# Gated delta-rule layer followed by rotary and mixed attention layers in fp32

A Trainium2 kernel in raw Bass, and a series of changes to it. Each change is traced through the code, then its result is given.

The program records instructions in five `Queue` objects, one per engine, and plays them in one block. `Queue.do` increments a semaphore per instruction and, unless `chain=False`, first waits for that queue's own previous instruction. Phase A walks eight head pairs `j`: six `invert` lanes build triangular inverses in slots 0 to 5 on PSUM banks 0 to 5, then `scan` runs interleaved with `project` and `project_z`, and each pair's result is stored to one row of `D["scratch"]`. Later phases load all rows into `yT`, apply the output product, and run attention heads through `rows`, three lanes at a time, with a `pv` product per head. Buffers share words of one arena and the eight PSUM banks are reused, so tokens, among them those held in `prev`, `bank_free`, `lane_last`, `t_pt` and `everything()`, order each reuse.

## The inputs

The reference program's inputs, by name, type and shape:

~~~text
x: float32 [1, 512, 1024]
c: float32 [1, 1024]
ctx: float32 [1, 256, 1024]
c_ctx: float32 [1024]
norm_g: float32 [2, 1024]
ada_w: float32 [2, 1024, 3072]
ada_b: float32 [2, 3072]
dn_w_in: float32 [1, 1024, 6208]
dn_conv_w: float32 [1, 5, 4096]
dn_a_log: float32 [1, 2, 16]
dn_dt_bias: float32 [1, 2, 16]
dn_o_norm_g: float32 [1, 128]
dn_w_out: float32 [1, 2048, 1024]
att_w_in: float32 [1, 1024, 2560]
att_q_norm_g: float32 [1, 128]
att_k_norm_g: float32 [1, 128]
att_w_out: float32 [1, 1024, 1024]
final_norm_g: float32 [1024]
mem_2: float32 [1, 256, 1024]
positions_2: int32 [1, 512]
g_pre_mix_2: float32 [1, 1024]
w_in_2: float32 [1, 1024, 8864]
b_gate_2: float32 [1, 3072]
mla_q_norm_2: float32 [1, 384]
w_uq_2: float32 [1, 384, 768]
mla_kv_norm_2: float32 [1, 256]
w_ukv_2: float32 [1, 256, 1024]
g_mem_2: float32 [1, 1024]
w_mem_kv_2: float32 [1, 1024, 1024]
w_br_mla_2: float32 [1, 512, 1024]
w_br_dil_2: float32 [1, 512, 1024]
w_br_mem_2: float32 [1, 512, 1024]
w_o_2: float32 [1, 1024, 1024]
g_post_mix_2: float32 [1, 1024]
g_pre_ffn_2: float32 [1, 1024]
w_ffn_up_2: float32 [1, 1024, 5632]
conv_w_2: float32 [1, 3, 5632]
conv_b_2: float32 [1, 5632]
w_ffn_down_2: float32 [1, 2816, 1024]
g_post_ffn_2: float32 [1, 1024]
~~~

## The kernel

This version passes the check below. Parts that the changes do not touch are left out, as marked.

~~~python
import math
from contextlib import ExitStack
import numpy as np
import concourse.bass as bass
from concourse import mybir
F32 = mybir.dt.float32
I32 = mybir.dt.int32
ALU = mybir.AluOpType
ACT = mybir.ActivationFunctionType
AX = mybir.AxisListType.X
MUL, ADD, SUB = ALU.mult, ALU.add, ALU.subtract
LN_SET = "natural_log_exp_and_others"
T_ALL, T_CTX, T_LAT = 768, 256, 512
EPS = 1e-6
class Queue:
    def __init__(self, new_sem, name):
        self.new_sem, self.name, self.part = new_sem, name, 0
        self.ops, self.met = [], {}
        self.sem, self.count = new_sem(name + "0"), 0
        self.last = None
    def wait(self, *toks):
        for tok in toks:
            if tok is None:
                continue
            if isinstance(tok, list):
                self.wait(*tok)
                continue
            sem, value = tok
            if self.met.get(id(sem), 0) < value:
                self.met[id(sem)] = value
                self.ops.append(lambda e, s=sem, v=value: e.wait_ge(s, v))
    def do(self, make, *toks, chain=True):
        if self.count >= 30000:
            self.wait(self.last)
            self.part += 1
            self.sem, self.count = self.new_sem(f"{self.name}{self.part}"), 0
        self.wait(*toks)
        if chain:
            self.wait(self.last)
        self.count += 1
        self.ops.append(lambda e, m=make, s=self.sem: m(e).then_inc(s, 1))
        self.last = (self.sem, self.count)
        return self.last
    def quiet(self, make):
        self.ops.append(lambda e, m=make: m(e))
    def dma(self, sem, dst, src, *toks):
        self.wait(*toks)
        sem.count += 16
        self.ops.append(lambda e, d=dst, s=src, h=sem.sem: e.dma_start(d, s).then_inc(h, 16))
        return (sem.sem, sem.count)
    def play(self, e):
        for op in self.ops:
            op(e)
class _Dma:
    def __init__(self, sem):
        self.sem, self.count = sem, 0
def bc(ap, axis, shape):
    return ap.unsqueeze(axis).to_broadcast(shape)
CONST = {}
NCONST = 0
# ... lines 61 to 68 left out
    def put(name, value):
        a[:, slice(*CONST[name])] = value
# ... lines 71 to 99 left out
def axial_tables():
    t = np.arange(512)
    row, col = (t // 64).astype(np.float32), (t % 64).astype(np.float32)
    inv = np.float32(10000.0) ** (-np.arange(0, 64, 2, dtype=np.float32) / np.float32(64))
    ang = np.zeros((128, 512), np.float32)
    for m in range(128):
        ang[m] = (row if m < 64 else col) * inv[m % 32]
    return np.concatenate([np.cos(ang), np.sin(ang)], 1).astype(np.float32)
NEG = -1e30
# ... lines 109 to 113 left out
    def table(slope, dist, valid, dilation):
        out.append(np.where(valid, -slope * (dist * dilation).astype(np.float32), np.float32(NEG)))
# ... lines 116 to 125 left out
VECS = {}
NVEC = 0
# ... lines 128 to 132 left out
def program(nc, D, stop=None):
    ctx = ExitStack()
    with ctx:
        def new_sem(name):
            return ctx.enter_context(nc.semaphore(name))
        WORDS = 53200
        arena = ctx.enter_context(nc.sbuf_tensor("arena", [128, WORDS], F32))
        ps = ctx.enter_context(nc.psum_tensor("ps", [128, 8, 512], F32))
        psf = ps[:, :, :].rearrange("p b n -> p (b n)")
        top = [0]
        def take(n):
            a = top[0]
            top[0] += n
            assert top[0] <= WORDS, top[0]
            return arena[:, a:a + n]
        pe, dve, act, pool, sp = (Queue(new_sem, n) for n in ("pe", "dve", "act", "pool", "sp"))
        def dsem(name):
            return _Dma(new_sem(name))
        def mm(out, lhsT, rhs, start, stop):
            pe.quiet(lambda e: e.matmul(out, lhsT, rhs, start=start, stop=stop))
        def mmt(out, lhsT, rhs, start, stop):
            return pe.do(lambda e: e.matmul(out, lhsT, rhs, start=start, stop=stop), chain=False)
        def tr(out, src, n=128):
            pe.quiet(lambda e: e.transpose(out, src, ident[0:n, 0:n]))
        def trt(out, src, n=128):
            return pe.do(lambda e: e.transpose(out, src, ident[0:n, 0:n]), chain=False)
        def vtt(out, a, b, op, *toks):
            return dve.do(lambda e: e.tensor_tensor(out, a, b, op), *toks)
        def vts(out, a, s1, s2, op0, op1, *toks):
            if op1 is None:
                return dve.do(lambda e: e.tensor_scalar(out, a, s1, s2, op0), *toks)
            return dve.do(lambda e: e.tensor_scalar(out, a, s1, s2, op0, op1), *toks)
        def vstt(out, a, s, b, op0, op1, *toks):
            return dve.do(lambda e: e.scalar_tensor_tensor(out, a, s, b, op0, op1), *toks)
        def vcopy(out, a, *toks):
            return dve.do(lambda e: e.tensor_copy(out, a), *toks)
        def ptt(out, a, b, op, *toks):
            return pool.do(lambda e: e.tensor_tensor(out, a, b, op), *toks)
        def aact(out, a, func, *toks, bias=None, scale=None, accum=None):
            kw = {}
            if bias is not None:
                kw["bias"] = bias
            if scale is not None:
                kw["scale"] = scale
            if accum is not None:
                kw["accum_out"] = accum
            return act.do(lambda e: e.activation(out, a, func, **kw), *toks)
        def acopy(out, a, *toks, scale=None):
            return aact(out, a, ACT.Copy, *toks, scale=scale)
        def table(name):
            act.quiet(lambda e: e.preload_act_table_set(name))
        def finish_block():
            block = ctx.enter_context(nc.Block())
            @block.tensor
            def _(e):
                pe.play(e)
            @block.vector
            def _(e):
                dve.play(e)
            @block.scalar
            def _(e):
                act.play(e)
            @block.gpsimd
            def _(e):
                pool.play(e)
            @block.sync
            def _(e):
                sp.play(e)
        cst = take(NCONST)
        vec = take(NVEC)
        def K(name, a=0, b=None):
            lo, hi = CONST[name]
            return cst[:, lo + a:hi if b is None else lo + b]
        def V(name, a=0, b=None):
            lo, hi = VECS[name]
            return vec[:, lo + a:hi if b is None else lo + b]
# ... lines 209 to 213 left out
        RING, SLOT = 2, 4096
# ... lines 215 to 217 left out
        def wload(*parts):
            i = ring_at[0] % len(ring)
            ring_at[0] += 1
            tok, at = None, 0
            for src in parts:
                n = src.shape[1]
                tok = sp.dma(ring_sem[i], ring[i][:, at:at + n], src, ring_free[i])
                at += n
            return i, ring[i], tok
# ... lines 227 to 267 left out
        def modv(layer, c, v):
            return mod[:, layer * 48 + 2 * c + v:layer * 48 + 2 * c + v + 1]
        def gAv(layer, c, v):
            return gA[:, layer * 16 + 2 * c + v:layer * 16 + 2 * c + v + 1]
        SEGS = [(256, 512, 0), (0, 256, 1)]
        def mean_square(src, n, width, banks, sq, ready, rstd, free, div):
            t = None
            wide = width > 512
            sqt = [None] * len(sq)
            for k in range(n):
                s = sq[k % len(sq)]
                t_sq = aact(s[:, 0:width], src(k), ACT.Square, ready, sqt[k % len(sq)])
                pe.wait(t_sq, free)
                if wide:
                    mm(psf[:, banks * 512:banks * 512 + 512], ones, s[:, 0:512], k == 0, k == n - 1)
# ... lines 283 to 291 left out
        def modulate(layer, out, between=None):
            t_r, _ = mean_square(lambda k: hT[:, k * T_ALL:(k + 1) * T_ALL], 8, T_ALL, 3, sq,
                                 [t_h, t_mod, bank_free[3], bank_free[4]], rstd, None, 1024.0)
            if between:
                between()
            t = None
            for k in range(8):
                o = out[:, k * T_ALL:(k + 1) * T_ALL]
                vtt(o, hT[:, k * T_ALL:(k + 1) * T_ALL], rstd, MUL, t_r, t_mod[layer])
                for a, n, v in SEGS:
                    t = vts(o[:, a:a + n], o[:, a:a + n], gAv(layer, k, v), modv(layer, k, v), MUL, ADD)
            return t
# ... lines 304 to 312 left out
        i, w, t_w = wload(D["w_ab"])
        pe.wait(t_w, t_u)
        for c in range(6):
            for k in range(8):
# ... lines 317 to 345 left out
        def dch(x):
            return x.rearrange("p (c d h) -> p d c h", c=6, d=2)
# ... lines 348 to 355 left out
        def cols(x, c, d, h0, n=2):
            a = c * 32 + d * 16 + h0
            return x[:, a:a + n]
# ... lines 359 to 361 left out
        vN = [take(2 * T_ALL) for _ in range(2)]
        zg_ = [take(2 * T_ALL) for _ in range(2)]
        onorm = take(128)
        t_on = act.dma(s_small, onorm, D["o_norm_g"].partition_broadcast(128), t_small)
        Yf = take(6 * 512)
        PT = take(6 * 512)
        S = take(512)
        mark_r = top[0]
        rr, vn, vd, qs = (take(512) for _ in range(4))
        oF, oB = take(6 * 256), take(6 * 256)
        mark_s = top[0]
        raw = [take(774), take(774)]
        cv = [take(770) for _ in range(4)]
        sqA = take(T_ALL)
        rsA = take(T_ALL)
        top[0] = mark_s
        LANES, RATE = 6, 2
        slots = [[take(512) for _ in range(4)] for _ in range(4)]
        end_l = top[0]
        top[0] = mark_r
        slots += [[take(512) for _ in range(4)] for _ in range(2)]
        top[0] = end_l
        def u4(x):
            return x.rearrange("p (d h s) -> p d h s", d=2, h=2)
        prev = {}
        def project(j, weights):
            par = j % 2
            i, w, t_w = weights
            t_tile = [None]
            wv = w.rearrange("p (k m) -> p k m", k=8)
            for r in raw:
                pool.do(lambda e, r=r: e.memset(r[:, 0:2], 0.0), prev.get("slots"))
                pool.do(lambda e, r=r: e.memset(r[:, 258:260], 0.0))
                t_pad = pool.do(lambda e, r=r: e.memset(r[:, 772:774], 0.0))
            t_c, t_s, t_qk = [None] * 4, [None] * 4, [None] * 2
            dst = [qT[par], kT[par]]
            def tile_(n):
                b = 0
                pe.wait(t_w, bank_free[b], bank_free[b + 1], t_u)
                for k in range(8):
                    mm(ps[:, b, :], wv[:, k, n * 128:n * 128 + 128],
# ... lines 403 to 463 left out
            yield
            pe.wait(t_qk[1], bank_free[0], bank_free[1], prev.get(("kN", par)))
            for c in range(6):
                t = (trt if c == 5 else tr)(ps[:, c // 4, (c % 4) * 128:(c % 4) * 128 + 128],
# ... lines 468 to 501 left out
        def invert(j, c, slot, made, out):
            par = j % 2
            t_qk = made[0]
            T1, KB, AT, X = slots[slot]
            Y = Yf[:, c * 512:c * 512 + 512]
            NB, Q = KB, T1
            b0 = b1 = slot
            h0 = 2 * j
            gsl = gt.rearrange("p (c d h) -> p c d h", c=6, d=2)[:, c, :, h0:h0 + 2]
            t = pool.do(lambda e: e.tensor_tensor(
                u4(X), bc(K("strict").rearrange("p (d s) -> p d s", d=2), 2, [128, 2, 2, 128]),
                bc(gsl, 3, [128, 2, 2, 128]), MUL), t_g, made[0], prev.get("p_done"),
                *([prev.get(x) for x in ("vn", "vd", "qs", "oF")] if slot > 3 else []))
            pe.wait(t, bank_free[b0])
            for u in range(4):
                t = (mmt if u == 3 else mm)(ps[:, b0, u * 128:u * 128 + 128], X[:, u * 128:u * 128 + 128],
                                            K("tri", (u // 2) * 128, (u // 2) * 128 + 128), True, True)
            t_e = aact(T1, ps[:, b0, :], ACT.Exp, t)
            bank_free[b0] = t_e
            yield
            kc, qc = kT[par][:, c * 128:c * 128 + 128], qT[par][:, c * 128:c * 128 + 128]
            pe.wait(t_qk, bank_free[b1])
            mm(ps[:, b1, 0:128], kc, kc, True, True)
            t = mmt(ps[:, b1, 128:256], kc, qc, True, True)
            for u in range(4):
                bcol = cols(beta, c, u // 2, h0 + u % 2, 1)
                t_kb = acopy(KB[:, u * 128:u * 128 + 128], ps[:, b1, 0:128], t, t_small, scale=bcol)
            vtt(u4(T1), u4(T1), bc(K("tri").rearrange("p (d s) -> p d s", d=2), 2, [128, 2, 2, 128]), MUL, t_e)
            t_at = vtt(AT, T1, KB, MUL, t_kb)
            o = PT[:, c * 512:c * 512 + 512].rearrange("p (u s) -> p u s", u=4)
            t_pt = vtt(o, T1.rearrange("p (u s) -> p u s", u=4), bc(ps[:, b1, 128:256], 1, [128, 4, 128]),
                       MUL, prev.get("Yf"))
            bank_free[b1] = t_pt
            yield
            def blocks(lv, *toks):
                m = K("mask", lv * 256, lv * 256 + 256).rearrange("p (d s) -> p d s", d=2)
                return pool.do(lambda e: e.tensor_tensor(u4(NB), u4(AT), bc(m, 2, [128, 2, 2, 128]), MUL),
                               *toks)
            def un(x, u):
                return x[:, u * 128:u * 128 + 128]
            identB = bc(ident, 1, [128, 4, 128])
            def v4(x):
                return x.rearrange("p (u s) -> p u s", u=4)
            t_nb = blocks(1, t_at)
            vtt(u4(Y), u4(AT), bc(K("mask", 0, 256).rearrange("p (d s) -> p d s", d=2), 2, [128, 2, 2, 128]), MUL,
                prev.get("Yf"))
            t_y = vtt(v4(Y), v4(Y), identB, ADD)
            t_x = None
            for lv in range(1, 7):
                pe.wait(t_y, bank_free[b0])
                for u in range(4):
                    t = (trt if u == 3 else tr)(ps[:, b0, u * 128:u * 128 + 128], un(Y, u))
                t_x = acopy(X, ps[:, b0, :], t)
                bank_free[b0] = t_x
                yield
                pe.wait(t_x, t_nb, bank_free[b1])
                for u in range(4):
                    t = (mmt if u == 3 else mm)(ps[:, b1, u * 128:u * 128 + 128], un(NB, u), un(X, u),
                                                True, True)
                t_p = t
                t_q = vtt(v4(Q), ps[:, b1, :].rearrange("p (u s) -> p u s", u=4), identB, ADD, t_p)
                bank_free[b1] = t_q
                if lv < 6:
                    t_nb = blocks(lv + 1, t_p)
                yield
                pe.wait(t_q, bank_free[b0])
                for u in range(4):
                    t = (mmt if u == 3 else mm)(ps[:, b0, u * 128:u * 128 + 128], un(Q, u), un(Y, u),
                                                True, True)
                t_y = acopy(Y, ps[:, b0, :], t)
                bank_free[b0] = t_y
                yield
            prev[("slot", slot)] = [t_y, t]
            out[c] = [t_y, t_pt]
        def scan(j, made, inv, z_made):
            par = j % 2
            t_qk, t_k, t_v, _ = made
            h0 = 2 * j
            zg = zg_[par]
            t_S = pool.do(lambda e: e.memset(S, 0.0), prev.get("S"))
            pe.wait(prev["slots"])
            vv = vN[par].rearrange("p (c h e) -> p c h e", c=6, h=2)
            order = list(zip([0, 1, 2, 3, 4, 5], [1, 0, 5, 4, 3, 2]))
            t_vd = t_su = None
            for step, cc in enumerate(order):
# ... lines 587 to 624 left out
                yield
                pe.wait(t_vd, t_k, bank_free[7])
                for d in range(2):
                    c = cc[d]
# ... lines 629 to 647 left out
                bank_free[6] = prev["qs"] = t
                yield
            prev["S"] = [t_S, t_su]
            prev[("qk", par)] = prev[("kN", par)] = prev[("vN", par)] = [t_su, t_r, t_qs]
            prev["Yf"] = [t_o]
            t_sum = t
            t = vtt(oF, oF, oB, ADD)
            t = aact(oB, oF, ACT.Square, t)
            o3 = oF.rearrange("p (c e) -> p c e", e=128)
            t = dve.do(lambda e: e.tensor_reduce(rr[:, 0:12], oB.rearrange("p (c e) -> p c e", e=128), AX, ADD),
                       t)
            aact(rr[:, 0:12], rr[:, 0:12], ACT.Ln, t, bias=eps, scale=1.0 / 128)
            t = aact(rr[:, 0:12], rr[:, 0:12], ACT.Exp, scale=-0.5)
            yield
            vtt(o3, o3, bc(rr[:, 0:12], 2, [128, 12, 128]), MUL, t)
            prev["gated"] = vtt(oF, oF, zg, MUL, z_made[0])
        def finish(j):
            y = zg_[j % 2]
            pe.wait(prev["gated"], bank_free[4], bank_free[5], bank_free[6])
            for h in range(2):
                for c in range(6):
                    n = h * 6 + c
                    t = (trt if n == 11 else tr)(ps[:, 4 + n // 4, (n % 4) * 128:(n % 4) * 128 + 128],
                                                 oF[:, c * 256 + h * 128:c * 256 + h * 128 + 128])
            prev["oF"] = t
            t = acopy(y, psf[:, 2048:2048 + 1536], t)
            bank_free[4] = bank_free[5] = bank_free[6] = t
            prev[("zg", j % 2)] = s_y[0] = act.dma(sem_y, D["scratch"][j], y, t)
        sem_y, s_y = dsem("s_y"), [None]
        def run(*gens):
            gens = list(gens)
            while gens:
                for g in list(gens):
                    try:
                        next(g)
                    except StopIteration:
                        gens.remove(g)
        def turn(g, n=1):
            for _ in range(n):
                try:
                    next(g)
                except StopIteration:
                    return False
            return True
        w_p, w_zj = wload(D["w_dn"][0]), wload(D["w_z"][0])
        run(project(0, w_p))
        z_made = [None]
        z, z_on = project_z(0, w_zj, z_made), True
        for j in range(8):
            made, z_j = return_[0], z_made
            inv, live = {}, []
            w_p = wload(D["w_dn"][j + 1]) if j < 7 else None
            for count in range(100):
                if count == 2 and j:
                    finish(j - 1)
                for lane in range(RATE * count, min(LANES, RATE * (count + 1))):
                    live.append(invert(j, lane, lane, made, inv))
                live = [g for g in live if turn(g)]
                if count > 1 or j == 0:
                    z_on = z_on and turn(z)
                if not (live or z_on):
                    break
            prev["slots"] = [prev[("slot", s)] for s in range(LANES)]
            sc_ = scan(j, made, inv, z_j)
            p = project(j + 1, w_p) if j < 7 else iter(())
            z_made, z_banks[0] = [None], 2
            z, z_on = (project_z(j + 1, wload(D["w_z"][j + 1]), z_made), True) if j < 7 else (None, False)
            scan_on, p_on, count = True, True, 0
            while scan_on or p_on:
                scan_on = scan_on and turn(sc_)
                p_on = p_on and turn(p)
                if count >= 4:
                    z_on = z_on and turn(z)
                count += 1
            while z_open[0]:
                z_on = turn(z)
            z_banks[0] = 6
        finish(7)
        if stop == "A":
            act.wait(s_y[0])
            finish_block()
            return
        def everything():
            return [q.last for q in (pe, dve, act, pool) if q.last is not None]
        top[0] = mark_0
        start = everything() + [s_y[0], t_on]
        ring.append(take(SLOT))
        ring_sem.append(dsem("ring2"))
        ring_free.append(start)
        hT = take(8 * T_ALL)
        mark_b = top[0]
        yT = take(16 * T_ALL)
        t_h = sp.dma(s_h, hT, D["xT"], start)
        t_y = act.dma(sem_y, yT.rearrange("p (j n) -> p j n", j=8), D["scratch"].rearrange("j p n -> p j n"),
                      start)
        def out_product(slabs, tiles_in_slab, nk, src, width, use, ready, first=0):
            n = 0
            for parts in slabs:
                i, w, t_w = wload(*parts)
                m = tiles_in_slab
                for x in range(m):
                    b = first + 2 * (n % 2) if width > 512 else first + n % 4
                    pe.wait(t_w, ready, bank_free[b], bank_free[b + 1] if width > 512 else None)
                    for k in range(nk):
                        lhsT = w[:, (k * m + x) * 128:(k * m + x) * 128 + 128]
                        if width > 512:
                            s = src(k)
                            mm(ps[:, b, :], lhsT, s[:, 256:768], k == 0, k == nk - 1)
                            t = (mmt if k == nk - 1 else mm)(ps[:, b + 1, 0:256], lhsT, s[:, 0:256],
                                                             k == 0, k == nk - 1)
                        else:
                            t = (mmt if k == nk - 1 else mm)(ps[:, b, 0:width], lhsT, src(k),
                                                             k == 0, k == nk - 1)
                    r = use(n, b, t)
                    bank_free[b] = r
                    if width > 512:
                        bank_free[b + 1] = r
                    n += 1
                ring_free[i] = t
            return r
        def add_gated(layer, width):
            def use(n, b, t):
                o = hT[:, n * T_ALL:(n + 1) * T_ALL]
                r = vstt(o[:, 256:768], ps[:, b, :], modv(layer, 16 + n, 0), o[:, 256:768], MUL, ADD, t, t_h)
                if width > 512:
                    r = vstt(o[:, 0:256], ps[:, b + 1, 0:256], modv(layer, 16 + n, 1), o[:, 0:256], MUL, ADD)
                return r
            return use
        t_h = out_product([[D["dn_out"][n]] for n in range(4)], 2, 16, lambda k: yT[:, k * T_ALL:(k + 1) * T_ALL],
                          T_ALL, add_gated(0, T_ALL), t_y)
        if stop == "A2":
            t = act.dma(s_small, D["dbg"], hT, t_h)
            act.wait(t)
            finish_block()
            return
        top[0] = mark_b
        uT = take(8 * T_ALL)
        mark_c = top[0]
        rstd = take(T_ALL)
        sq = [take(T_ALL), take(T_ALL)]
        bank_free[3] = bank_free[4] = everything()
        t_mod[1] = [t_mod[1]] + everything()
        t_u = modulate(1, uT)
        top[0] = mark_c
        start = everything()
        qT4 = take(8 * 512)
        zT = take(8 * 512)
        kT2 = take(2 * T_ALL)
        vN2 = take(6 * 256)
        ax = take(1024)
        t_ax = act.dma(s_small, ax, D["axial"], start)
        mark_n = top[0]
        sqb, rsb = take(T_ALL), take(T_ALL)
        sqn = [take(T_ALL), take(T_ALL)]
        def rope(x, perm, cos, sin, b, ready, p0=0, p1=128):
            np_ = 128 if p1 == 128 else 96
            pe.wait(ready, bank_free[b])
            t = mmt(ps[0:np_, b, :], perm, x[0:np_], True, True)
            t = vtt(sqb[p0:p1, 0:512], ps[p0:p1, b, :], sin, MUL, t, t_ax, everything())
            bank_free[b] = t
            vtt(x[p0:p1], x[p0:p1], cos, MUL)
            return vtt(x[p0:p1], x[p0:p1], sqb[p0:p1, 0:512], ADD)
        def norm_rope(x, r, width, g, s, ready):
            t = aact(sqn[s][:, 0:width], x, ACT.Square, ready, everything())
            yield
            pe.wait(t, bank_free[4], bank_free[5])
            t = mmt(ps[:, 4, :], ones, sqn[s][:, 0:512], True, True)
            if width > 512:
                t = mmt(ps[:, 5, 0:width - 512], ones, sqn[s][:, 512:width], True, True)
            t = aact(rsb[:, 0:width], psf[:, 2048:2048 + width], ACT.Ln, t, dve.last, bias=eps, scale=1.0 / 128.0)
            bank_free[4] = bank_free[5] = t
            t = aact(rsb[:, 0:width], rsb[:, 0:width], ACT.Exp, scale=-0.5)
            t = vstt(x, x, g, rsb[:, 0:width], MUL, MUL, t)
            yield
            roped[0] = rope(r, K("perm"), ax[:, 0:512], ax[:, 512:1024], 6, t)
        roped = [None]
        def advance(gens):
            for g in list(gens):
                if next(g, True):
                    gens.remove(g)
        def lat(k):
            return uT[:, k * T_ALL + 256:(k + 1) * T_ALL]
        def use_q(n, b, t):
            x = qT4[:, n * 512:(n + 1) * 512]
            r = acopy(x, ps[:, b, :], t, start)
            advance(going)
            going.append(norm_rope(x, x, 512, V("qn_g"), n % 2, r))
            next(going[-1])
            return r
        going = []
        out_product([[D["att_in"][n]] for n in range(2)], 4, 8, lat, 512, use_q, t_u)
        i, w, t_w = wload(D["att_in"][2])
        wv = w.rearrange("p (k m) -> p k m", k=8)
        for n in range(2):
            pe.wait(t_w, bank_free[2 * n], bank_free[2 * n + 1])
            for k in range(8):
                mm(ps[:, 2 * n, :], wv[:, k, n * 128:n * 128 + 128], lat(k), k == 0, k == 7)
                t = (mmt if k == 7 else mm)(ps[:, 2 * n + 1, 0:256], wv[:, k, n * 128:n * 128 + 128],
                                            uT[:, k * T_ALL:k * T_ALL + 256], k == 0, k == 7)
            x = kT2[:, n * T_ALL:(n + 1) * T_ALL]
            acopy(x[:, 256:768], ps[:, 2 * n, :], t, start)
            t = acopy(x[:, 0:256], ps[:, 2 * n + 1, 0:256], t)
            bank_free[2 * n] = bank_free[2 * n + 1] = t
            advance(going)
            going.append(norm_rope(x, x[:, 256:768], T_ALL, V("kn_g"), n % 2, t))
            next(going[-1])
        for c in range(6):
            pe.wait(bank_free[c % 4])
            for k in range(8):
                t = (mmt if k == 7 else mm)(ps[:, c % 4, 0:256], uT[:, k * T_ALL + c * 128:k * T_ALL + c * 128 + 128],
                                            wv[:, k, 256:512], k == 0, k == 7)
            t_v = bank_free[c % 4] = acopy(vN2[:, c * 256:c * 256 + 256], ps[:, c % 4, 0:256], t)
            advance(going)
        t_k = roped[0]
        ring_free[i] = t
        def use_z(n, b, t):
            return aact(zT[:, n * 512:(n + 1) * 512], ps[:, b, :], ACT.Silu, t, start)
        t_z = out_product([[D["att_in"][n]] for n in (3, 4)], 4, 8, lat, 512, use_z, t_u)
        table(LN_SET)
        top[0] = mark_n
        start = everything()
        PL = [take(T_ALL) for _ in range(3)]
        small = take(3 * 8)
        PTs = [take(6 * 512) for _ in range(2)]
        t_pt = {0: start, 1: start}
        lane_last = [start, start, start]
        def rows(lane, width, scores, ready, scale, dst, bias=None, keep=None):
            b = 2 * lane
            P = PL[lane][:, 0:width]
            sm = small[:, lane * 8:lane * 8 + 8]
            nm, den = sm[:, 1:2], sm[:, 2:3]
            if keep is not None:
                nm, den = keep
            pe.wait(ready, bank_free[b], bank_free[b + 1])
            t = scores(b)
            src = psf[:, b * 512:b * 512 + width]
            if bias is not None:
                vstt(P, src, scale, bias, MUL, ADD, t, lane_last[lane])
                src, es = P, 1.0
            else:
                es = scale
            dve.do(lambda e, o=sm[:, 0:1], s=src: e.reduce_max(o, s, AX), t, lane_last[lane])
            t = vts(nm, sm[:, 0:1], -es, None, MUL, None)
            t = aact(P, src, ACT.Exp, t, lane_last[lane], bias=nm, scale=es, accum=den)
            bank_free[b] = bank_free[b + 1] = t
            yield
            dve.do(lambda e, o=sm[:, 3:4], s=den: e.reciprocal(o, s), t)
            t = vts(P, P, sm[:, 3:4], None, MUL, None)
            nk = width // 128
            pe.wait(t, bank_free[b])
            for c in range(nk):
                t = (trt if c == nk - 1 else tr)(psf[:, b * 512 + c * 128:b * 512 + c * 128 + 128],
                                                 P[:, c * 128:c * 128 + 128])
            out, toks = dst()
            t = acopy(out, psf[:, b * 512:b * 512 + width].rearrange("p (c q) -> p c q", q=128), t, toks)
            bank_free[b] = bank_free[b + 1] = lane_last[lane] = t
            done[0] = t
            yield
        done = [None]
        def lanes(units):
            at, live, free = 0, [], [0, 1, 2]
            pending = []
            while at < len(units) or live or pending:
                while free and at < len(units) and not (pending and len(pending) > 1):
                    kind, f = units[at]
                    at += 1
                    if kind == "f":
                        pending.append((f, [u for u in live]))
                        continue
                    lane = free.pop(0)
                    live.append([lane, f(lane)])
                for u in list(live):
                    try:
                        next(u[1])
                    except StopIteration:
                        live.remove(u)
                        free.append(u[0])
                while pending and not any(any(u is x for x in live) for u in pending[0][1]):
                    pending.pop(0)[0]()
        units = []
        t_yv = [None]
        for h in range(8):
            kv = h // 4
            PTh = PTs[h % 2].rearrange("p (c q) -> p c q", c=6)
            toks = {}
            for q4 in range(4):
                def unit(lane, h=h, kv=kv, q4=q4, PTh=PTh, toks=toks):
                    def scores(b):
                        q = qT4[:, h * 512 + q4 * 128:h * 512 + q4 * 128 + 128]
                        mm(ps[:, b, :], q, kT2[:, kv * T_ALL:kv * T_ALL + 512], True, True)
                        return mmt(ps[:, b + 1, 0:256], q, kT2[:, kv * T_ALL + 512:kv * T_ALL + 768], True, True)
                    def go():
                        yield from rows(lane, T_ALL, scores, t_k, 128.0 ** -0.5,
                                        lambda: (PTh[:, :, q4 * 128:q4 * 128 + 128], t_pt[h % 2]))
                        toks[q4] = done[0]
                    return go()
                units.append(("u", unit))
            def pv(h=h, kv=kv, PTh=PTh, toks=toks):
                b = 6 + h % 2
                pe.wait(list(toks.values()), t_v, bank_free[b])
                for c in range(6):
                    t = (mmt if c == 5 else mm)(ps[:, b, :], vN2[:, c * 256 + kv * 128:c * 256 + kv * 128 + 128],
                                                PTh[:, c, :], c == 0, c == 5)
                t_pt[h % 2] = t
                z = zT[:, h * 512:(h + 1) * 512]
                bank_free[b] = t_yv[0] = vtt(z, ps[:, b, :], z, MUL, t, t_z)
            units.append(("f", pv))
        lanes(units)
        t_h = out_product([[D["att_out"][n]] for n in range(2)], 4, 8, lambda k: zT[:, k * 512:(k + 1) * 512],
# ... lines 957 to 959 left out
        X = take(8 * 512)
# ... lines 961 to 967 left out
        if stop == "B":
            t = act.dma(s_small, D["dbg"], X, t_x)
            act.wait(t)
            finish_block()
            return
        start = everything()
        s_c = dsem("s_c")
        def norm_to(out, src, n, g, div, ready):
            t, _ = mean_square(lambda k: src[:, k * 512:(k + 1) * 512], n, 512, 4, sq5,
                               [ready] + everything(), r5, bank_free[4], div)
            bank_free[4] = everything()
            for k in range(n):
                t2 = vstt(out[:, k * 512:(k + 1) * 512], src[:, k * 512:(k + 1) * 512], g[:, k:k + 1], r5,
                          MUL, MUL, t)
            return t2
        t_hn = norm_to(hn, X, 8, V("pre_mix"), 1024.0, t_x)
        def hk(k):
            return hn[:, k * 512:(k + 1) * 512]
# ... lines 986 to 994 left out
        TWO_PI = 2.0 * math.pi
        MAGIC = 12582912.0
# ... lines 997 to 1004 left out
        PI = 3.1415925
# ... lines 1006 to 1027 left out
        def into(buf, func=None):
            def use(n, b, t):
                return acopy(buf[:, n * 512:(n + 1) * 512], ps[:, b, :], t, start)
            return use
# ... lines 1032 to 1074 left out
        def lane_buffers(width, pt):
            nonlocal_["PL"] = None
            start = everything()
            PL[:] = [take(width) for _ in range(3)]
            PTs[:] = [take(pt) for _ in range(2)]
            t_pt[0] = t_pt[1] = start
            lane_last[:] = [start] * 3
# ... lines 1082 to 1087 left out
        for h in range(8):
            PTh = PTs[h % 2].rearrange("p (c q) -> p c q", c=4)
            toks = {}
            for q4 in range(4):
                def unit(lane, h=h, q4=q4, PTh=PTh, toks=toks):
                    n = 128 * (q4 + 1)
                    def scores(b):
                        return mmt(ps[:, b, 0:n], qm[0:96, h * 512 + q4 * 128:h * 512 + q4 * 128 + 128],
                                   km[0:96, h * 512:h * 512 + n], True, True)
                    def go():
                        yield from rows(lane, n, scores, [t_qh[h], t_kh[h // 2], t_kk, t_wide], 96.0 ** -0.5,
                                        lambda: (PTh[:, 0:q4 + 1, q4 * 128:q4 * 128 + 128], t_pt[h % 2]),
                                        bias=wide[:, 512 - n:512])
                        toks[q4] = done[0]
                    return go()
                units.append(("u", unit))
            def pv(h=h, PTh=PTh, toks=toks):
                b, p = 6 + (h // 2) % 2, 64 * (h % 2)
                pe.wait(list(toks.values()), t_vm, bank_free[b])
                for c in range(4):
                    t = (mmt if c == 3 else mm)(ps[p:p + 64, b, c * 128:512],
                                                vm[:, c * 512 + h * 64:c * 512 + h * 64 + 64],
                                                PTh[:, c, c * 128:512], c == 0, c == 3)
                t_pt[h % 2] = t
                if h % 2:
                    bank_free[b] = t_ym[0] = vcopy(y_mla[:, (h // 2) * 512:(h // 2 + 1) * 512], ps[:, b, :], t)
# ... lines 1114 to 1116 left out
        if stop == "C1":
            t = act.dma(s_small, D["dbg"][:, 0:2048], y_mla, t_ym[0])
            act.wait(t)
            finish_block()
            return
# ... lines 1122 to 1125 left out
        O = take(12 * 512)
        NM, DEN, LSE = take(48), take(48), take(48)
# ... lines 1128 to 1131 left out
        def natural(x, g):
            if g == 0:
                return x.rearrange("p (r l) -> p r l", r=4)
            if g == 1:
                return x.rearrange("p (l r) -> p r l", r=4)
            return x.rearrange("p (l m f) -> p m f l", m=4, f=4)
# ... lines 1138 to 1142 left out
        for g in range(3):
# ... lines 1144 to 1166 left out
            for h in range(4):
                PTh = PTs[h % 2].rearrange("p (q c) -> p q c", c=256)
                toks = {}
                for q4 in range(4):
                    def unit(lane, h=h, q4=q4, PTh=PTh, toks=toks, g=g):
                        two = g == 0 and q4 > 0
                        n = 256 if two else 128
# ... lines 1174 to 1178 left out
                        idx = g * 16 + h * 4 + q4
                        def scores(b):
                            return mmt(ps[:, b, 0:n], qd[:, h * 512 + q4 * 128:h * 512 + q4 * 128 + 128],
                                       kd[:, k0:k0 + n], True, True)
                        def go():
                            yield from rows(lane, n, scores, [t_dq, t_dk, t_tab], 128.0 ** -0.5,
                                            lambda: (PTh[:, q4, 0:n].rearrange("p (c q) -> p c q", q=128),
                                                     t_pt[h % 2]),
                                            bias=bias, keep=(NM[:, idx:idx + 1], DEN[:, idx:idx + 1]))
                            toks[q4] = done[0]
                        return go()
                    units.append(("u", unit))
                def pv(h=h, PTh=PTh, toks=toks, g=g):
                    b = 6 + h % 2
                    pe.wait(list(toks.values()), t_dv, bank_free[b])
                    for q4 in range(4):
                        two = g == 0 and q4 > 0
# ... lines 1196 to 1211 left out
        LB = [take(512) for _ in range(3)]
# ... lines 1213 to 1242 left out
        if stop == "C2":
            t = act.dma(s_small, D["dbg"][:, 0:2048], y_dil, t_yd)
            act.wait(t)
            finish_block()
            return
# ... lines 1248 to 1267 left out
        def use_ke(n, b, t):
            return acopy(ke[:, n * 256:(n + 1) * 256], ps[:, b, 0:256], t)
# ... lines 1270 to 1279 left out
        for h in range(4):
            PTh = PTs[h % 2].rearrange("p (c q) -> p c q", c=2)
            toks = {}
            for q4 in range(4):
                def unit(lane, h=h, q4=q4, PTh=PTh, toks=toks):
                    def scores(b):
                        return mmt(ps[:, b, 0:256], qe[:, h * 512 + q4 * 128:h * 512 + q4 * 128 + 128],
                                   ke[:, h * 256:(h + 1) * 256], True, True)
                    def go():
                        yield from rows(lane, 256, scores, [t_mq, t_ke], 128.0 ** -0.5,
                                        lambda: (PTh[:, :, q4 * 128:q4 * 128 + 128], t_pt[h % 2]))
                        toks[q4] = done[0]
                    return go()
                units.append(("u", unit))
            def pv(h=h, PTh=PTh, toks=toks):
                b = 6 + h % 2
                pe.wait(list(toks.values()), t_ve, bank_free[b])
                for c in range(2):
                    t = (mmt if c == 1 else mm)(ps[:, b, :], ve[:, c * 512 + h * 128:c * 512 + h * 128 + 128],
                                                PTh[:, c, :], c == 0, c == 1)
                t_pt[h % 2] = t
                bank_free[b] = t_ye[0] = vcopy(y_mem[:, h * 512:(h + 1) * 512], ps[:, b, :], t)
# ... lines 1302 to 1304 left out
        if stop == "C3":
            t = act.dma(s_small, D["dbg"][:, 0:2048], y_mem, t_ye[0])
            act.wait(t)
            finish_block()
            return
        top[0] = mark_d
        start = everything()
        M = take(8 * 512)
# ... lines 1313 to 1344 left out
        R = hn
# ... lines 1346 to 1355 left out
        A = take(22 * 512)
# ... lines 1357 to 1395 left out
def _tiles(w, width):
    k, n = w.shape
    v = w.reshape(k // 128, 128, n // width, width).transpose(2, 1, 0, 3)
    return np.ascontiguousarray(v).reshape(n // width, 128, k // 128 * width)
def _cols(v):
    return v.reshape(-1, 128).T
def _feat(x):
    t, f = x.shape
    return np.ascontiguousarray(x.T.reshape(f // 128, 128, t).transpose(1, 0, 2)).reshape(128, -1)
def layout(a):
    D = {}
# ... lines 1407 to 1464 left out
_SCRATCH = (8, 128, 1536)
def kernel(**inputs):
# ... lines 1467 to 1470 left out
    D = {n: nc.dram_tensor(f"in_{n}", a.shape, mybir.dt.from_np(a.dtype), kind="ExternalInput").ap()
         for n, a in arrays.items()}
    D["scratch"] = nc.dram_tensor("scratch", _SCRATCH, F32, kind="Internal").ap()
    D["out"] = nc.dram_tensor("out_y", (128, 4096), F32, kind="ExternalOutput").ap()
# ... lines 1475 to 1479 left out
~~~

## The check

Each version is built for the chip and then run in the instruction-level simulator with its race detector on. The run must end, and the outputs must be finite and agree with the reference within bounds. A version can fail by a data race (a PSUM bank conflict among them), a semaphore race, a deadlock, NaN or inf, wrong values, a read of memory that it has not written, or a refusal by the build. The simulator fills memory that was never written with NaN and refuses most reads of bytes that still belong to an earlier tile.

## Change 1, to the kernel above

~~~diff
--- before.py
+++ after.py
@@ -785,6 +785,7 @@
         mark_c = top[0]
         rstd = take(T_ALL)
         sq = [take(T_ALL), take(T_ALL)]
+        t_u = modulate_again = None
         bank_free[3] = bank_free[4] = everything()
         t_mod[1] = [t_mod[1]] + everything()
         t_u = modulate(1, uT)
@@ -796,9 +797,8 @@
         vN2 = take(6 * 256)
         ax = take(1024)
         t_ax = act.dma(s_small, ax, D["axial"], start)
-        mark_n = top[0]
         sqb, rsb = take(T_ALL), take(T_ALL)
-        sqn = [take(T_ALL), take(T_ALL)]
+        t_sq = t_rs = None
         def rope(x, perm, cos, sin, b, ready, p0=0, p1=128):
             np_ = 128 if p1 == 128 else 96
             pe.wait(ready, bank_free[b])
@@ -807,34 +807,25 @@
             bank_free[b] = t
             vtt(x[p0:p1], x[p0:p1], cos, MUL)
             return vtt(x[p0:p1], x[p0:p1], sqb[p0:p1, 0:512], ADD)
-        def norm_rope(x, r, width, g, s, ready):
-            t = aact(sqn[s][:, 0:width], x, ACT.Square, ready, everything())
-            yield
-            pe.wait(t, bank_free[4], bank_free[5])
-            t = mmt(ps[:, 4, :], ones, sqn[s][:, 0:512], True, True)
+        def norm_fm(x, width, g, b, ready, div=128.0):
+            t = aact(sqb[:, 0:width], x, ACT.Square, ready, everything())
+            pe.wait(t, bank_free[b], bank_free[b + 1])
+            t = mmt(ps[:, b, :], ones, sqb[:, 0:512], True, True)
             if width > 512:
-                t = mmt(ps[:, 5, 0:width - 512], ones, sqn[s][:, 512:width], True, True)
-            t = aact(rsb[:, 0:width], psf[:, 2048:2048 + width], ACT.Ln, t, dve.last, bias=eps, scale=1.0 / 128.0)
-            bank_free[4] = bank_free[5] = t
+                t = mmt(ps[:, b + 1, 0:width - 512], ones, sqb[:, 512:width], True, True)
+            t = aact(rsb[:, 0:width], psf[:, b * 512:b * 512 + width], ACT.Ln, t, bias=eps, scale=1.0 / div)
+            bank_free[b] = bank_free[b + 1] = t
             t = aact(rsb[:, 0:width], rsb[:, 0:width], ACT.Exp, scale=-0.5)
-            t = vstt(x, x, g, rsb[:, 0:width], MUL, MUL, t)
-            yield
-            roped[0] = rope(r, K("perm"), ax[:, 0:512], ax[:, 512:1024], 6, t)
-        roped = [None]
-        def advance(gens):
-            for g in list(gens):
-                if next(g, True):
-                    gens.remove(g)
+            return vstt(x, x, g, rsb[:, 0:width], MUL, MUL, t)
         def lat(k):
             return uT[:, k * T_ALL + 256:(k + 1) * T_ALL]
+        t_q = [None] * 8
         def use_q(n, b, t):
             x = qT4[:, n * 512:(n + 1) * 512]
             r = acopy(x, ps[:, b, :], t, start)
-            advance(going)
-            going.append(norm_rope(x, x, 512, V("qn_g"), n % 2, r))
-            next(going[-1])
+            t_q[n] = norm_fm(x, 512, V("qn_g"), 4, r)
+            t_q[n] = rope(x, K("perm"), ax[:, 0:512], ax[:, 512:1024], 6, t_q[n])
             return r
-        going = []
         out_product([[D["att_in"][n]] for n in range(2)], 4, 8, lat, 512, use_q, t_u)
         i, w, t_w = wload(D["att_in"][2])
         wv = w.rearrange("p (k m) -> p k m", k=8)
@@ -848,23 +839,20 @@
             acopy(x[:, 256:768], ps[:, 2 * n, :], t, start)
             t = acopy(x[:, 0:256], ps[:, 2 * n + 1, 0:256], t)
             bank_free[2 * n] = bank_free[2 * n + 1] = t
-            advance(going)
-            going.append(norm_rope(x, x[:, 256:768], T_ALL, V("kn_g"), n % 2, t))
-            next(going[-1])
+            t = norm_fm(x, T_ALL, V("kn_g"), 4, t)
+            t_k = rope(x[:, 256:768], K("perm"), ax[:, 0:512], ax[:, 512:1024], 6, t)
         for c in range(6):
             pe.wait(bank_free[c % 4])
             for k in range(8):
                 t = (mmt if k == 7 else mm)(ps[:, c % 4, 0:256], uT[:, k * T_ALL + c * 128:k * T_ALL + c * 128 + 128],
                                             wv[:, k, 256:512], k == 0, k == 7)
             t_v = bank_free[c % 4] = acopy(vN2[:, c * 256:c * 256 + 256], ps[:, c % 4, 0:256], t)
-            advance(going)
-        t_k = roped[0]
         ring_free[i] = t
         def use_z(n, b, t):
             return aact(zT[:, n * 512:(n + 1) * 512], ps[:, b, :], ACT.Silu, t, start)
         t_z = out_product([[D["att_in"][n]] for n in (3, 4)], 4, 8, lat, 512, use_z, t_u)
         table(LN_SET)
-        top[0] = mark_n
+        top[0] = top[0] - 2 * T_ALL
         start = everything()
         PL = [take(T_ALL) for _ in range(3)]
         small = take(3 * 8)
@@ -937,7 +925,7 @@
                         mm(ps[:, b, :], q, kT2[:, kv * T_ALL:kv * T_ALL + 512], True, True)
                         return mmt(ps[:, b + 1, 0:256], q, kT2[:, kv * T_ALL + 512:kv * T_ALL + 768], True, True)
                     def go():
-                        yield from rows(lane, T_ALL, scores, t_k, 128.0 ** -0.5,
+                        yield from rows(lane, T_ALL, scores, [t_q[h], t_k], 128.0 ** -0.5,
                                         lambda: (PTh[:, :, q4 * 128:q4 * 128 + 128], t_pt[h % 2]))
                         toks[q4] = done[0]
                     return go()
~~~

The change replaces the staged `norm_rope` generators with straight-line `norm_fm` and `rope` calls, squares into `sqb` instead of the `sqn` pair, and rewinds `top[0]` by `2 * T_ALL`. Two things are to be checked: whether each new write of `sqb` and `rsb` waits for the last reader of the old contents, and whether `t_q[h]` and `t_k` cover the roped `qT4` and `kT2` before `scores` reads them.

`norm_fm` opens with `aact(sqb[:, 0:width], x, ACT.Square, ready, everything())`, and `everything()` holds the newest token of the four engine queues. The old readers are the `ones` product on PE, `rope`'s last `vtt` for `sqb`, and the `vstt` for `rsb`. DVE instructions are chained, and the Trainium skill's page "TensorE: Matmul & The Clock Gate" says matmuls complete in program order, so the newest tokens cover all three. `Ln` rewrites `rsb` behind that Square on the chained Act queue. In `rope`, the DVE write of `sqb` waits for `rope`'s own PE product, which is later than the `ones` product. Both buffers are safe.

`t_q[n]` is the token of `rope`'s closing `ADD`, the last write of that head's 512 columns, and `rows` waits `[t_q[h], t_k]`. `t_k` ends as the second key tile's token; the DVE chain puts the first tile's `vstt` and `rope` ahead of it. The rewind of 2 × 768 words returns `top[0]` to where `sqb` began, and `start` is taken after all of this.

Verdict: it passes the check.

Result: the version passed the check.

## Change 2, on top of change 1

This one passes the check and is taken as given; some later changes start from it.

~~~diff
--- before.py
+++ after.py
@@ -375,7 +375,7 @@
         sqA = take(T_ALL)
         rsA = take(T_ALL)
         top[0] = mark_s
-        LANES, RATE = 6, 2
+        LANES, RATE, ZR, ZS = 6, 2, 1, 4
         slots = [[take(512) for _ in range(4)] for _ in range(4)]
         end_l = top[0]
         top[0] = mark_r
@@ -542,10 +542,9 @@
             identB = bc(ident, 1, [128, 4, 128])
             def v4(x):
                 return x.rearrange("p (u s) -> p u s", u=4)
-            t_nb = blocks(1, t_at)
-            vtt(u4(Y), u4(AT), bc(K("mask", 0, 256).rearrange("p (d s) -> p d s", d=2), 2, [128, 2, 2, 128]), MUL,
-                prev.get("Yf"))
-            t_y = vtt(v4(Y), v4(Y), identB, ADD)
+            t = blocks(0, t_at)
+            t_y = vtt(v4(Y), v4(NB), identB, ADD, t, prev.get("Yf"))
+            t_nb = blocks(1, t_y)
             t_x = None
             for lv in range(1, 7):
                 pe.wait(t_y, bank_free[b0])
@@ -660,19 +659,20 @@
             t = aact(rr[:, 0:12], rr[:, 0:12], ACT.Exp, scale=-0.5)
             yield
             vtt(o3, o3, bc(rr[:, 0:12], 2, [128, 12, 128]), MUL, t)
-            prev["gated"] = vtt(oF, oF, zg, MUL, z_made[0])
-        def finish(j):
-            y = zg_[j % 2]
-            pe.wait(prev["gated"], bank_free[4], bank_free[5], bank_free[6])
+            t = vtt(oF, oF, zg, MUL, z_made[0])
+            prev[("zg", par)] = t
+            pe.wait(t, bank_free[4], bank_free[5], bank_free[6])
             for h in range(2):
                 for c in range(6):
                     n = h * 6 + c
                     t = (trt if n == 11 else tr)(ps[:, 4 + n // 4, (n % 4) * 128:(n % 4) * 128 + 128],
                                                  oF[:, c * 256 + h * 128:c * 256 + h * 128 + 128])
             prev["oF"] = t
-            t = acopy(y, psf[:, 2048:2048 + 1536], t)
+            yield
+            t = acopy(oB[:, 0:1536], psf[:, 2048:2048 + 1536], t)
             bank_free[4] = bank_free[5] = bank_free[6] = t
-            prev[("zg", j % 2)] = s_y[0] = act.dma(sem_y, D["scratch"][j], y, t)
+            s_y[0] = act.dma(sem_y, D["scratch"][j], oB, t)
+            prev["oF"] = [prev["oF"], s_y[0]]
         sem_y, s_y = dsem("s_y"), [None]
         def run(*gens):
             gens = list(gens)
@@ -698,13 +698,10 @@
             inv, live = {}, []
             w_p = wload(D["w_dn"][j + 1]) if j < 7 else None
             for count in range(100):
-                if count == 2 and j:
-                    finish(j - 1)
                 for lane in range(RATE * count, min(LANES, RATE * (count + 1))):
                     live.append(invert(j, lane, lane, made, inv))
                 live = [g for g in live if turn(g)]
-                if count > 1 or j == 0:
-                    z_on = z_on and turn(z)
+                z_on = z_on and turn(z, ZR)
                 if not (live or z_on):
                     break
             prev["slots"] = [prev[("slot", s)] for s in range(LANES)]
@@ -716,13 +713,12 @@
             while scan_on or p_on:
                 scan_on = scan_on and turn(sc_)
                 p_on = p_on and turn(p)
-                if count >= 4:
+                if count >= ZS:
                     z_on = z_on and turn(z)
                 count += 1
             while z_open[0]:
                 z_on = turn(z)
             z_banks[0] = 6
-        finish(7)
         if stop == "A":
             act.wait(s_y[0])
             finish_block()
~~~

## Change 3, to the kernel above

~~~diff
--- before.py
+++ after.py
@@ -375,7 +375,7 @@
         sqA = take(T_ALL)
         rsA = take(T_ALL)
         top[0] = mark_s
-        LANES, RATE = 6, 2
+        LANES, RATE, ZR, ZS = 6, 1, 1, 8
         slots = [[take(512) for _ in range(4)] for _ in range(4)]
         end_l = top[0]
         top[0] = mark_r
@@ -542,10 +542,9 @@
             identB = bc(ident, 1, [128, 4, 128])
             def v4(x):
                 return x.rearrange("p (u s) -> p u s", u=4)
-            t_nb = blocks(1, t_at)
-            vtt(u4(Y), u4(AT), bc(K("mask", 0, 256).rearrange("p (d s) -> p d s", d=2), 2, [128, 2, 2, 128]), MUL,
-                prev.get("Yf"))
-            t_y = vtt(v4(Y), v4(Y), identB, ADD)
+            t = blocks(0, t_at)
+            t_y = vtt(v4(Y), v4(NB), identB, ADD, t, prev.get("Yf"))
+            t_nb = blocks(1, t_y)
             t_x = None
             for lv in range(1, 7):
                 pe.wait(t_y, bank_free[b0])
@@ -894,6 +893,7 @@
             dve.do(lambda e, o=sm[:, 3:4], s=den: e.reciprocal(o, s), t)
             t = vts(P, P, sm[:, 3:4], None, MUL, None)
             nk = width // 128
+            yield
             pe.wait(t, bank_free[b])
             for c in range(nk):
                 t = (trt if c == nk - 1 else tr)(psf[:, b * 512 + c * 128:b * 512 + c * 128 + 128],
@@ -902,13 +902,12 @@
             t = acopy(out, psf[:, b * 512:b * 512 + width].rearrange("p (c q) -> p c q", q=128), t, toks)
             bank_free[b] = bank_free[b + 1] = lane_last[lane] = t
             done[0] = t
-            yield
         done = [None]
         def lanes(units):
             at, live, free = 0, [], [0, 1, 2]
             pending = []
             while at < len(units) or live or pending:
-                while free and at < len(units) and not (pending and len(pending) > 1):
+                while free and at < len(units) and len(pending) < 2:
                     kind, f = units[at]
                     at += 1
                     if kind == "f":
@@ -916,6 +915,7 @@
                         continue
                     lane = free.pop(0)
                     live.append([lane, f(lane)])
+                    break
                 for u in list(live):
                     try:
                         next(u[1])
~~~

The change starts one `invert` lane per round, forms the first `Y` through `blocks(0)`, moves the second `yield` of `rows` before the transposes, and launches one unit per pass of `lanes`. Two things are to be checked: whether `pv` has set `t_pt[h % 2]` before a later head's `dst()` reads it, and whether `NB` is rewritten only after `t_y` has consumed it.

A unit now runs in three turns: scores and `Exp`; the reciprocal and the scaling of `P`; the transposes, `dst()` and the copy, with `toks[q4] = done[0]` set in that same turn. `lanes` takes entries in order while `len(pending) < 2` and pops `pending` from the front. When a unit of head h launches, the `pv` entries of heads 0 to h − 1 have all been taken and one at most is unpopped, that of h − 1. So `pv` of h − 2 has been issued, and `t_pt[h % 2]` holds its token before `dst()` of head h reads it. The `break` spaces the launches.

`NB` is `KB`, and `blocks(0, t_at)` writes it after the DVE product that read `KB`. `t_y` adds `identB` under the pool token `t`; `blocks(1, t_y)` overwrites `NB` behind that read, and `blocks(lv + 1, t_p)` waits for the PE products that used it. With `RATE` at 1, lanes 4 and 5 start in rounds 4 and 5, after `finish(j - 1)` in round 2 has set `prev["oF"]`.

Verdict: it passes the check.

Result: the version passed the check.

## Change 4, on top of change 1

~~~diff
--- before.py
+++ after.py
@@ -698,8 +698,6 @@
             inv, live = {}, []
             w_p = wload(D["w_dn"][j + 1]) if j < 7 else None
             for count in range(100):
-                if count == 2 and j:
-                    finish(j - 1)
                 for lane in range(RATE * count, min(LANES, RATE * (count + 1))):
                     live.append(invert(j, lane, lane, made, inv))
                 live = [g for g in live if turn(g)]
~~~

The change removes the `finish(j - 1)` call made at `count == 2`, leaving the `finish(7)` call after the loop. Two things are to be checked: whether all eight rows of `D["scratch"]` are written before `yT` reads them, and whether lanes 4 and 5, whose slots overlay `rr`, `vn`, `vd`, `qs`, `oF` and the first words of `oB`, still wait on a `prev["oF"]` that covers the last reader of `oF`.

The store `act.dma(sem_y, D["scratch"][j], y, t)` stands in `finish`, and the call left is `finish(7)`. For j = 1 to 7 the round loop no longer enters that body, so rows 0 to 6 get no store and only row 7 is written. `start` waits `s_y[0]`, the token of a single transfer with value 16, and the `yT` load then reads eight rows of 128 × 1536 words, seven of them never written.

The printed assignment of `prev["oF"]` is also in `finish`, and `wait` skips a None token. The last reader of `oF` in a scan is now the DVE product behind `prev["gated"]`. In round 2, lane 0 is turned before lanes 4 and 5; it puts `blocks(1, t_at)` on pool and `pe.wait(t_y, bank_free[b0])` on PE, and both tokens lie behind that product on the chained DVE queue. The slot writes follow on pool and, through PE, on Act, so this place holds. The seven unwritten rows hold NaN, and the load of `yT` reads them.

Verdict: it produces NaN or inf.

Result: the version produced NaN or inf.

~~~text
NonfiniteError: scratch has 1376256 nan elements, 87.5%
~~~

## Change 5, to the kernel above

~~~diff
--- before.py
+++ after.py
@@ -894,6 +894,7 @@
             dve.do(lambda e, o=sm[:, 3:4], s=den: e.reciprocal(o, s), t)
             t = vts(P, P, sm[:, 3:4], None, MUL, None)
             nk = width // 128
+            yield
             pe.wait(t, bank_free[b])
             for c in range(nk):
                 t = (trt if c == nk - 1 else tr)(psf[:, b * 512 + c * 128:b * 512 + c * 128 + 128],
@@ -902,13 +903,12 @@
             t = acopy(out, psf[:, b * 512:b * 512 + width].rearrange("p (c q) -> p c q", q=128), t, toks)
             bank_free[b] = bank_free[b + 1] = lane_last[lane] = t
             done[0] = t
-            yield
         done = [None]
         def lanes(units):
             at, live, free = 0, [], [0, 1, 2]
             pending = []
             while at < len(units) or live or pending:
-                while free and at < len(units) and not (pending and len(pending) > 1):
+                while free and at < len(units) and len(pending) < 2:
                     kind, f = units[at]
                     at += 1
                     if kind == "f":
@@ -916,6 +916,7 @@
                         continue
                     lane = free.pop(0)
                     live.append([lane, f(lane)])
+                    break
                 for u in list(live):
                     try:
                         next(u[1])
~~~

The change moves the second `yield` of `rows` ahead of the transposes and makes `lanes` launch at most one unit per pass. Two things are to be checked: whether `toks` holds all four tokens of a head when its `pv` runs, and whether `dst()` reads `t_pt[h % 2]` only after the `pv` that last used that `PTs` buffer has been issued.

After the move, the last turn of a unit issues the transposes, `dst()` and the copy, sets `done[0]`, and returns into `go`, which runs `toks[q4] = done[0]` before `StopIteration`. A unit leaves `live` only on that exception. Each head's "f" entry follows its four "u" entries, and `pending.append((f, [u for u in live]))` records the units still running. `pv` is called once none of them is in `live`; units that had ended earlier have stored their tokens. All four values of q4 are present in `toks`.

Before launching, the inner loop requires `len(pending) < 2`, the same test as `not (pending and len(pending) > 1)`. A unit of head h follows the entries of h − 2 and h − 1, and `pending` empties from the front, so `pv` of h − 2 has been called and has set `t_pt[h % 2]`. `dst()` runs two turns after the first. In that span the lane keeps its own banks 2 × lane and 2 × lane + 1 and its own `P`, whose next writer waits `lane_last[lane]`.

Verdict: it passes the check.

Result: the version passed the check.

## Change 6, on top of change 2

~~~diff
--- before.py
+++ after.py
@@ -375,7 +375,7 @@
         sqA = take(T_ALL)
         rsA = take(T_ALL)
         top[0] = mark_s
-        LANES, RATE, ZR, ZS = 6, 2, 1, 4
+        LANES, RATE, ZR, ZS = 6, 1, 1, 8
         slots = [[take(512) for _ in range(4)] for _ in range(4)]
         end_l = top[0]
         top[0] = mark_r
@@ -701,7 +701,8 @@
                 for lane in range(RATE * count, min(LANES, RATE * (count + 1))):
                     live.append(invert(j, lane, lane, made, inv))
                 live = [g for g in live if turn(g)]
-                z_on = z_on and turn(z, ZR)
+                if count > 1 or j == 0:
+                    z_on = z_on and turn(z)
                 if not (live or z_on):
                     break
             prev["slots"] = [prev[("slot", s)] for s in range(LANES)]
~~~

The change starts one `invert` lane per round, delays `project_z` during the inversion until `count > 1` for `j` above 0, and raises `ZS` to 8. Two things are to be checked: whether `z_made[0]` is set before `scan` multiplies `oF` by `zg`, and whether lanes 4 and 5 still wait for the last users of `vn`, `vd`, `qs`, `oF` and `oB`.

`z_made` is handed to `project_z`, and `scan` gets the same list through `z_j`. For j above 0, `project_z` is passed over in rounds 0 and 1 and then, unless it has already ended, has a turn in every round until it ends. Lane 0 keeps `live` non-empty through its 20 yields, and `if not (live or z_on): break` needs `z_on` false as well, so the generator has ended when the loop breaks and `scan` is built. Any turns in these rounds meet lanes on banks 0 to 5, while `z_banks[0]` is 6.

Slot 4 lies on `rr`, `vn`, `vd` and `qs`, slot 5 on `oF` and `oB[:, 0:512]`. Lanes 4 and 5 start in rounds 4 and 5, long after `scan` of j − 1 stored `[prev["oF"], s_y[0]]`. That transfer waits the Act copy, which waits the twelfth transpose, which waits DVE's gating product. Act and DVE are chained, and the Trainium skill's page "TensorE: Matmul & The Clock Gate" has matmuls complete in program order, so `s_y[0]` covers the scan's work on all three. Pool, which makes the first write of each slot, is itself chained.

Verdict: it passes the check.

Result: the version passed the check.

## Change 7, on top of change 2

~~~diff
--- before.py
+++ after.py
@@ -375,7 +375,7 @@
         sqA = take(T_ALL)
         rsA = take(T_ALL)
         top[0] = mark_s
-        LANES, RATE, ZR, ZS = 6, 2, 1, 4
+        LANES, RATE, ZR, ZS = 6, 1, 1, 8
         slots = [[take(512) for _ in range(4)] for _ in range(4)]
         end_l = top[0]
         top[0] = mark_r
@@ -516,8 +516,7 @@
             for u in range(4):
                 t = (mmt if u == 3 else mm)(ps[:, b0, u * 128:u * 128 + 128], X[:, u * 128:u * 128 + 128],
                                             K("tri", (u // 2) * 128, (u // 2) * 128 + 128), True, True)
-            t_e = aact(T1, ps[:, b0, :], ACT.Exp, t)
-            bank_free[b0] = t_e
+            t_e = aact(T1, ps[:, b0, :], ACT.Exp, t, prev.get("p_done"), prev.get(("slot", slot)))
             yield
             kc, qc = kT[par][:, c * 128:c * 128 + 128], qT[par][:, c * 128:c * 128 + 128]
             pe.wait(t_qk, bank_free[b1])
@@ -543,7 +542,7 @@
             def v4(x):
                 return x.rearrange("p (u s) -> p u s", u=4)
             t = blocks(0, t_at)
-            t_y = vtt(v4(Y), v4(NB), identB, ADD, t, prev.get("Yf"))
+            t_y = vtt(v4(Y), v4(NB), identB, ADD, t)
             t_nb = blocks(1, t_y)
             t_x = None
             for lv in range(1, 7):
@@ -567,7 +566,8 @@
                 for u in range(4):
                     t = (mmt if u == 3 else mm)(ps[:, b0, u * 128:u * 128 + 128], un(Q, u), un(Y, u),
                                                 True, True)
-                t_y = acopy(Y, ps[:, b0, :], t)
+                t_y = acopy(Y if lv < 6 else Yf[:, c * 512:c * 512 + 512], ps[:, b0, :], t,
+                            prev.get("Yf") if lv == 6 else None)
                 bank_free[b0] = t_y
                 yield
             prev[("slot", slot)] = [t_y, t]
~~~

The change alters `RATE` and `ZS`, drops `bank_free[b0] = t_e`, gives the `Exp` extra waits, and moves the `prev["Yf"]` wait from the first `Y` write to the last level. Two things are to be checked: whether the first write of `Y` still follows the previous scan's reads of `Yf`, and whether the `kc` products enter bank `b1` only after the `Exp` has read it.

`Y` is `Yf[:, c * 512:c * 512 + 512]`, and its first write, `t_y = vtt(v4(Y), v4(NB), identB, ADD, t)`, no longer names `prev.get("Yf")`. Earlier in the same lane DVE issues `t_pt`, whose tokens still include `prev.get("Yf")`. DVE is one chained queue, so that wait is behind it when `t_y` starts, and this place holds.

`b0 = b1 = slot`, so in lane 0 both are bank 0. In its first turn PE writes all 512 columns and Act is queued to run `Exp` over `ps[:, b0, :]`. In its next turn PE meets `pe.wait(t_qk, bank_free[b1])`. `bank_free[0]` is still the entry that the first products waited on, so PE has no wait on `t_e` here. The added tokens hold Act back, not these PE products. PE can write `kc` products into columns 0 to 255 while `Exp` is reading them. The Trainium skill's page "PSUM — Partial Sum Buffer" makes any two engines on one bank and quadrant at the same time a collision, and here the bytes overlap too.

Verdict: it fails with a data race.

Result: the version failed with a data race.

~~~text
PsumBankConflict: PSUM bank conflict (core 0): Activation READ(ps) and the earlier PE WRITE(ps) both use PSUM bank 0, partitions 0-31, and nothing orders them: the earlier instruction is PE instruction #309 and engine Activation is only synchronized with PE instructions through #303. Two engines may not access one 2048-byte PSUM bank within the same 32-partition quadrant at the same time, reads included and whether or not their bytes overlap (here partitions 0-127 on PE and 0-127 on Activation): the bank is one single-ported RAM per partition and the hardware does not arbitrate. On trn2 the NEFF runs to completion and NRT reports TRAINIUM_NC_ERROR_TYPE_PSUM_COLLISION (NRT_EXEC_COMPLETED_WITH_ERR, code 1004), a colliding read can return corrupted data and a colliding Activation or DVE write is mostly dropped; measured for every pairing of a PE write, an Activation read or write and a DVE read or write in one block, clean across quadrants and across banks. Order the two with a semaphore wait, or put them on different banks. (neuron-cc's scheduler fences such pairs, in a pass concourse does not run; Tile serializes the accesses to each PSUM bank.)
[cut]
~~~
